# Two-layer transformer: feed-forward blocks, softmax and stick-breaking attention, layer norms

A Trainium2 kernel in raw Bass, and a series of changes to it. Each change is traced through the code, then its result is given.

Each of the two layers runs a feed-forward half, an attention mixer and a second feed-forward half, and each step ends in a residual layer norm. Weights arrive as units of 2048 columns per partition in four `raw` buffers. The scalar engine copies a unit into `w_hi`, the vector engine subtracts it to get `w_lo`, and the tensor engine multiplies both parts. The first two units come through `first`, together with the transposed input. Per-engine instruction streams are ordered by counting semaphores: `raw_loaded`, `hi_done`, `lo_done` and `unit_used` for weights, and `qk_copied`, `qk_ready`, `scores_done` and others for the attention pairs.

## The inputs

The reference program's inputs, by name, type and shape:

~~~text
x: float32 [1, 256, 1024]
w_qkv_a: float32 [1, 1024, 3072]
w_o_a: float32 [1, 1024, 1024]
rel_bias: float32 [257, 16]
w_qkv_b: float32 [1, 1024, 3072]
w_o_b: float32 [1, 1024, 1024]
ffn_w_gate: float32 [2, 2, 1024, 2816]
ffn_w_up: float32 [2, 2, 1024, 2816]
ffn_w_down: float32 [2, 2, 2816, 1024]
ln_g: float32 [2, 3, 1024]
ln_b: float32 [2, 3, 1024]
~~~

## The kernel

This version passes the check below. Parts that the changes do not touch are left out, as marked.

~~~python
from contextlib import ExitStack
import concourse.bass as bass
from concourse import mybir
F32 = mybir.dt.float32
F32R = mybir.dt.float32r
ALU = mybir.AluOpType
ACT = mybir.ActivationFunctionType
AX_X = mybir.AxisListType.X
P = 128
SEQ, D, FF, HEADS, HD = 256, 1024, 2816, 16, 64
DEPTH = 2
ROWS = SEQ // P
KD = D // P
KF = FF // P
HALF = D // 2
CHUNK_F = 256
CHUNKS = FF // CHUNK_F
CLIP = 128
ATT_CHUNK = 64
GROUP = 4
GROUPS = HEADS // GROUP
PAIRS = HEADS // 2
SCALE = HD ** -0.5
ALPHA = (2.0 * DEPTH) ** 0.25
EPS = 1e-5
MASKED = -1e30
EARLY = [(k // 4, k % 4, k % 4 + 1) for k in range(8)] + [(2, 0, 2), (2, 2, 4), (3, 0, 2), (3, 2, 4)]
WARM_UP = 7
FIRST_ROW = 2 * CHUNK_F + SEQ
TURN_BETWEEN = [(6, 0), (7, 1)]
TURN_BETWEEN_MIX = [(3, 0), (5, 1)]
HELD = 3
RAW = 4
SPLIT = 5
UNITS_FFN = 2 * CHUNKS + KF // 2
VPARTS = 2
UNITS_MIX = 2 * VPARTS + PAIRS + GROUPS
FFN_UNIT = [0, UNITS_FFN + UNITS_MIX, 2 * UNITS_FFN + UNITS_MIX, 3 * UNITS_FFN + 2 * UNITS_MIX]
MIX_UNIT = [UNITS_FFN, 3 * UNITS_FFN + UNITS_MIX]
UNITS = 4 * UNITS_FFN + 2 * UNITS_MIX
FFN_NORM = [0, 2, 3, 5]
MIX_NORM = [1, 4]
PIECES = [(0, 2), (2, 4), (4, 8)]
PARTS = len(PIECES)
QUARTER = D // 4
NORMS = 3 * DEPTH
NORM_UNIT = [MIX_UNIT[0], FFN_UNIT[1], FFN_UNIT[2], MIX_UNIT[1], FFN_UNIT[3], UNITS]
NORM_SCALE = [(2 * ALPHA, 4 * EPS), (ALPHA, EPS), (2 * ALPHA, 4 * EPS)] * DEPTH
MIX_ORDERS = [
    [("v", 0, 0), ("v", 0, 1), ("qk", 0), ("v", 1, 0), ("qk", 1), ("qk", 2), ("v", 1, 1), ("qk", 3),
     ("qk", 4), ("qk", 5), ("qk", 6), ("o", 0), ("qk", 7), ("o", 1), ("o", 2), ("o", 3)]] * DEPTH
RELEASED = [("v", 0, 0), ("v", 0, 1), ("qk", 0), ("qk", 1), ("qk", 2), ("qk", 3), ("qk", 4), ("v", 1, 0),
            ("qk", 5), ("v", 1, 1), ("qk", 6), ("qk", 7), ("o", 0), ("o", 1), ("o", 2), ("o", 3)]
FILL_FIRST = [("v", 0, (0, 1, 2, 3))]
FILL = [[("v", 0, (4, 5))], [("v", 0, (6, 7))], [("v", 1, (0, 1))], [("v", 1, (2, 3))], [("v", 1, (4, 5, 6, 7))],
        [("o", 0, 0, 0)], [("o", 1, 0, 0)],
        [("o", 0, 0, 1), ("o", 0, 1, 0), ("o", 0, 1, 1), ("o", 1, 0, 1), ("o", 2, 0, 0)]]
FILL_TURNED = [("o", 2, 0, 1)]
BEFORE_PAIRS = [[("v", 0, (0, 1, 2))], [("v", 0, (3,))]]
BETWEEN_QK = [[("v", 0, (4, 5, 6, 7))], [("v", 1, (2, 3, 4))], [("o", 0, 0, 0)]]
BEHIND_TURN = [[("v", 1, (0, 1))], [("v", 1, (5, 6, 7))], [("o", 1, 0, 0)]]
LAST_PAIRS = [[("o", 0, 0, 1), ("o", 0, 1, 0), ("o", 1, 0, 1), ("o", 2, 0, 0)], [("o", 2, 0, 1)], [("o", 0, 1, 1)]]
LAST_OUT = [("o", 1, 1, 0), ("o", 1, 1, 1), ("o", 2, 1, 0), ("o", 2, 1, 1), ("o", 3, 1, 0)]
V_COPIED = {1: 0, 4: 1}
FFN_SLOTS = [j % 4 for j in range(24)] + [4, 0, 1, 2, 3, 0, 4, 2, 3]
DOUBLE = (0, 1)
MIX_SLOTS = [[0, 1, 4, 2, 3, 0, 3, 4, 1, 0, 4, 1, 0, 2, 3, 4]] * DEPTH
SLOT = [slot for m in range(DEPTH) for part in (FFN_SLOTS, MIX_SLOTS[m], FFN_SLOTS) for slot in part]
assert len(SLOT) == UNITS and len(FFN_SLOTS) == UNITS_FFN
assert all(sorted(RELEASED) == sorted(order) and len(order) == UNITS_MIX for order in MIX_ORDERS)
def mix_unit(m, *unit):
    return MIX_UNIT[m] + MIX_ORDERS[m].index(unit)
def uses_done(n):
    for m, at in enumerate(MIX_UNIT):
        if at <= n < at + UNITS_MIX:
            return at + RELEASED.index(MIX_ORDERS[m][n - at]) + 1
    return n + 1
def former(n):
    return max((k for k in range(n) if SLOT[k] == SLOT[n]), default=None)
HI_EARLY = [7, 8, None, None, 12, 13, None, 16]
HI_LATE = [None, 9, 10, 11, None, 14, 15, 17]
LO_EARLY = [None, 8, None, None, 12, 13, None, 16]
LO_LATE = [7, 9, 10, 11, None, 14, 15, 17]
KEYS = 384
SPANS = [(256, 384), (0, 256)]
DIAG = 128
def build(nc, x_in, first_in, units, bias, ln_g, ln_b, table, out):
    with ExitStack() as ctx:
        def sb(name, shape, dt=F32):
            return ctx.enter_context(nc.sbuf_tensor(name, shape, dt))
        def sem(name):
            return ctx.enter_context(nc.semaphore(name))
# ... lines 93 to 103 left out
        room = [hT_at + KF * SEQ * 4, hT_at + 2 * KF * SEQ * 4]
        def in_hT(which, name, shape):
            size = 4 * shape[1] * shape[2]
            place[which] += size
            assert place[which] <= room[which]
            return nc.alloc_sbuf_tensor_at(name, shape, F32, offset=place[which] - size)
# ... lines 110 to 141 left out
        psum = ctx.enter_context(nc.psum_tensor("psum", [P, 8, 512], F32))
        GU = [[psum[:, 0, :], psum[:, 1, :]], [psum[:, 2, :], psum[:, 3, :]]]
        TILE = [psum[:, 2:4, :], psum[:, 0:2, :]]
        TURN = psum[:, 4, :]
        Y = [[psum[:, 5, :], psum[:, 6, :]], [psum[:, 7, :], psum[:, 3, :]]]
        def XT(piece):
            a, b = PIECES[piece]
            return psum[:, 4 + piece, 0:(b - a) * P]
        Y_MIX = [[psum[:, 7, :], psum[:, 2, :]], [psum[:, 3, :], psum[:, 1, :]]]
        QK = psum[:, 2:4, :]
        SCORES = [psum[:, 0:2, 0:KEYS], psum[:, 5:7, 0:KEYS]]
        HEADOUTS = psum[:, 4, :].rearrange("p (k n) -> p k n", k=2)
        HEADOUT = [psum[:, 4, p * SEQ:(p + 1) * SEQ] for p in range(2)]
        def V_ACC(part, r):
            return psum[:, r if part == 0 else 7, :]
        raw_loaded = [sem(f"raw_loaded{s}") for s in range(RAW)]
        hi_done, lo_done, unit_used = sem("hi_done"), sem("lo_done"), sem("unit_used")
        late_hi = sem("late_hi")
        early_loaded = [sem(f"early_loaded{i}") for i in range(len(EARLY))]
        first_x_loaded, half_loaded = sem("first_x_loaded"), sem("half_loaded")
        half_hi, half_lo = sem("half_hi"), sem("half_lo")
        early_hi, early_lo = sem("early_hi"), sem("early_lo")
        x_loaded = sem("x_loaded")
        norm_loaded = sem("norm_loaded")
        first_hi, first_lo = sem("first_hi"), sem("first_lo")
        xT_psum, xT_hi_done, xT_lo_done = sem("xT_psum"), sem("xT_hi_done"), sem("xT_lo_done")
        gu_done = sem("gu_done")
# ... lines 169 to 187 left out
        block = ctx.enter_context(nc.Block())
        def as_gu(t):
            return t.rearrange("p (k n) -> p k n", k=KD // 2) if isinstance(t, bass.AP) else as_gu(t[:])
        def as_qkv(t):
            return t[:].rearrange("p (k n) -> p k n", k=KD)
        def as_rows(t):
            return t.rearrange("p (k n) -> p k n", k=2) if isinstance(t, bass.AP) else as_rows(t[:])
        def early_part(i):
            n, a, b = EARLY[i]
            if n < 2:
                return first[:, i * FIRST_ROW:i * FIRST_ROW + 2 * CHUNK_F].rearrange("p (k n) -> p k n", k=1)
            return as_gu(raw[n])[:, a:b, :]
        def first_half(j):
            return first[:, j * CHUNK_F:(j + 1) * CHUNK_F].rearrange("p (w n) -> p w n", w=2)
        def split_half(t, j):
            block = as_gu(t)[:, 0, :].rearrange("p (w j n) -> p j w n", w=2, j=2)
            return block[:, j, :, :]
        def first_x(k):
            return first[:, k * FIRST_ROW + 2 * CHUNK_F:(k + 1) * FIRST_ROW]
        def first_block(k, a=0, b=FIRST_ROW):
            return first[:, k * FIRST_ROW + a:k * FIRST_ROW + b], first_in[k * P:(k + 1) * P, a:b]
        def loads(n):
            return n // RAW
        def steps(f, c, j):
            return c * 2 + (f * 2 * (CHUNKS - 1) + j + 1)
        def hT_count(f, c, j=1):
            return c * 2 + (f * (2 * CHUNKS - 1) + j + 1)
        def early_wait(eng, n, k, early, done):
            for i, piece in enumerate(EARLY):
                if piece[:2] == (n, k) and piece[2] < 4:
                    eng.wait_ge(early, sum(x[2] < 4 for x in EARLY[:i + 1]))
                elif piece[:2] == (n, k):
                    eng.wait_ge(done, n + 1)
        def wait_v(eng, m, part, r):
            if r == 0:
                eng.wait_ge(v_done, m * VPARTS + part + 1)
            else:
                eng.wait_ge(unit_used, uses_done(mix_unit(m, "v", part, 1)))
        @block.sync
        def _(sp):
            def slot_free(n):
                sp.wait_ge(lo_done, n - RAW + 1)
            def load_first():
                sp.dma_start(*first_block(0, 0, CHUNK_F)).then_inc(half_loaded, 16)
                for k in range(1, KD):
                    sp.dma_start(*first_block(k)).then_inc(early_loaded[k], 16)
            def load_unit(n):
                s = n % RAW
                if n >= RAW + 2:
                    slot_free(n)
                for half in range(2):
                    sp.dma_start(as_rows(raw[s])[:, half, :], as_rows(units[n - 2])[:, half, :]
                                 ).then_inc(raw_loaded[s] if n >= RAW else early_loaded[KD + 2 * (n - 2) + half], 16)
            load_first()
            for n in range(2, UNITS):
# ... lines 243 to 246 left out
            for half in range(2):
                sp.wait_ge(x_ready, before_last + 2 + half)
                cols = slice(half * HALF, (half + 1) * HALF)
                sp.dma_start(out[0, 0:P, cols], x[:, 0, cols]).then_inc(stored, 16)
            for q in range(4):
                sp.wait_ge(x_ready, before_last + PARTS + q + 1)
                cols = slice(q * QUARTER, (q + 1) * QUARTER)
                sp.dma_start(out[0, P:SEQ, cols], x[:, 1, cols]).then_inc(stored, 16)
            sp.wait_ge(stored, 6 * 16)
        @block.tensor
        def _(pe):
            def unit_ready(n):
                pe.wait_ge(lo_done, n + 1)
            def transpose_x(t, r, pieces):
                for piece in pieces:
# ... lines 262 to 269 left out
            def xT_ready(t, r, k):
                for piece, (a, _) in enumerate(PIECES):
                    if a == k:
                        pe.wait_ge(xT_lo_done, (ROWS * (t - 1) + r) * PARTS + piece + 1)
            def three(acc, st, mv, first, last):
                pe.matmul(acc, st[0], mv[0], start=first, stop=False)
                pe.matmul(acc, st[0], mv[1], start=False, stop=False)
                return pe.matmul(acc, st[1], mv[0], start=False, stop=last)
            def gate_up(r, par, slot, n, release, t=None, between=(), khs=(0, 1)):
                for kh in khs:
                    s = (slot + kh) % 4
# ... lines 281 to 292 left out
                    if release and kh == 0:
                        last.then_inc(unit_used, 1)
                return last
            def turn_hidden(h_wait):
                pe.wait_ge(hidden_done, h_wait)
                for j in range(2):
                    for r in range(ROWS):
                        last = pe.transpose(TURN[:, (2 * j + r) * P:(2 * j + r + 1) * P],
                                            hidden[:, r, j * P:(j + 1) * P], ident[:])
                last.then_inc(hT_psum, 1)
            def tile_pair(f, c, j, slot, n):
                if f == 0 or not (isinstance(c, int) and c == 1):
                    pe.wait_ge(summed, steps(f, c, j) - 2)
                for kh in range(2):
# ... lines 307 to 310 left out
                    for k in range(4):
                        kk = 4 * kh + k
                        if j == 0 and by_piece:
                            early_wait(pe, n + kh, k, early_lo, lo_done)
                        for which in range(2):
                            at = which * CHUNK_F + j * P
# ... lines 317 to 322 left out
                    if j == 1 and kh == 0:
                        last.then_inc(unit_used, 1)
                return last
            def first_tiles():
                def blocks(kk, js):
                    early_wait(pe, kk // 4, kk % 4, early_hi, hi_done)
                    pe.wait_ge(first_lo, kk + 1)
                    hi, lo = as_gu(w_hi[kk // 4])[:, kk % 4, :], as_gu(w_lo[kk // 4])[:, kk % 4, :]
                    for j in js:
                        for which in range(2):
                            at = which * CHUNK_F + j * P
                            pe.matmul(TILE[j][:, which, :], hi[:, at:at + P], xT[:, kk, :, :],
                                      start=kk == 0, stop=False)
                    early_wait(pe, kk // 4, kk % 4, early_lo, lo_done)
                    for j in js:
                        for which in range(2):
                            at = which * CHUNK_F + j * P
                            last = pe.matmul(TILE[j][:, which, 0:SEQ], lo[:, at:at + P], xT[:, kk, 0, :],
                                             start=False, stop=kk == KD - 1)
                    return last
                def first_blocks():
                    hi, lo = as_gu(w_hi[0])[:, 0, :], as_gu(w_lo[0])[:, 0, :]
                    pe.wait_ge(first_lo, 1)
                    for j in range(2):
                        if j == 0:
                            pe.wait_ge(half_hi, 1)
                        else:
                            early_wait(pe, 0, 0, early_hi, hi_done)
                        for which in range(2):
                            at = which * CHUNK_F + j * P
                            pe.matmul(TILE[j][:, which, :], hi[:, at:at + P], xT[:, 0, :, :], start=True, stop=False)
                        if j == 0:
                            pe.wait_ge(half_lo, 1)
                        else:
                            early_wait(pe, 0, 0, early_lo, lo_done)
                        for which in range(2):
                            at = which * CHUNK_F + j * P
                            pe.matmul(TILE[j][:, which, 0:SEQ], lo[:, at:at + P], xT[:, 0, 0, :],
                                      start=False, stop=False)
                first_blocks()
                for kk in range(1, 4):
                    last = blocks(kk, (0, 1))
                last.then_inc(unit_used, 1)
                for j, done in ((0, gu_done), (1, unit_used)):
                    for kk in range(4, KD):
                        last = blocks(kk, (j,))
                    last.then_inc(done, 1)
            def chunk_tiles(f, c, cc, n, between=None):
                tile_pair(f, c, 0, 2 * cc, n).then_inc(gu_done, 1)
                if between:
                    between()
                tile_pair(f, c, 1, 2 * cc, n).then_inc(unit_used, 1)
            def last_quarter(q, d, n, count):
                s = SLOT[n]
# ... lines 377 to 383 left out
                return last
            def half_block(r, half, d, n, count, ready=None, y=Y, kks=(0, 1)):
                s = SLOT[n]
                rows, cols = slice(r * P, (r + 1) * P), slice(half * HALF, (half + 1) * HALF)
# ... lines 388 to 395 left out
            def ffn_matmul(f, t, finish):
# ... lines 397 to 399 left out
                else:
                    gate_up(0, 0, 0, n0, False, t, TURN_BETWEEN).then_inc(gu_done, 1)
                    transpose_x(t, 1, (2,))
                    gate_up(1, 0, 0, n0, True, t).then_inc(unit_used, 1)
                chunk_tiles(f, 1, 1, n0 + 2, (lambda: turn_hidden((f * CHUNKS + 1) * ROWS)) if f > 0 else None)
                with pe.Fori(1, CHUNKS // 2) as i:
# ... lines 406 to 409 left out
                for d in range(count - HELD):
# ... lines 411 to 414 left out
                    for r in range(ROWS):
                        for half in range(2):
                            last = half_block(r, half, d, n0 + d, count)
                    last.then_inc(unit_used, 1)
                pe.wait_ge(hT_lo_done, hT_count(f, CHUNKS - 1))
                for r in range(ROWS):
                    for half in range(2):
                        if (t, r, half) == (NORMS - 1, 1, 1):
                            for q in (2, 3):
                                for d in range(count - HELD, count):
                                    last = last_quarter(q, d, n0 + d, count)
                                    if q == 3:
                                        last.then_inc(unit_used, 1)
                                if q == 2:
                                    last.then_inc(y_done, 1)
# ... lines 430 to 504 left out
            def turn_probs(m, pp):
                pe.wait_ge(probs_ready, m * PAIRS + pp + 1)
                pr = probs[pp % 2]
                for h in range(2):
                    for to, at in ((0, 2 * P), (P, 0), (2 * P, P)):
                        last = pe.transpose(SCORES[pp % 2][:, h, to:to + P], pr[:, h, at:at + P], ident[:])
                last.then_inc(probsT_psum, 1)
# ... lines 512 to 524 left out
            def fill(m, todo):
                if todo[0] == "v":
                    v_block(m, 1, todo[1], todo[2])
                else:
                    out_half(m, *todo[1:])
# ... lines 530 to 601 left out
        def _(act):
            def load_table(function):
                act.activation(unread[:], power[:], function)
            def hi_part(n, raw_slot, count, slot, before):
                act.wait_ge(raw_loaded[raw_slot], count * 32)
                if before is not None:
                    act.wait_ge(unit_used, before)
                act.activation(w_hi[slot][:], raw[raw_slot][:], ACT.Copy).then_inc(hi_done, 1)
            def hi_unit(n):
                if n < UNITS:
                    before = former(n)
                    hi_part(n, n % RAW, loads(n), SLOT[n], None if before is None else uses_done(before))
            def hi_half(j):
                act.wait_ge(half_loaded if j == 0 else early_loaded[0], 16)
                act.activation(split_half(w_hi[0], j), first_half(j),
                               ACT.Copy).then_inc(half_hi if j == 0 else early_hi, 1)
            def hi_late(m, n, half):
                s = SLOT[n]
                cols = slice(half * D, (half + 1) * D)
                if half == 0:
                    act.wait_ge(raw_loaded[n % RAW], loads(n) * 32)
                    act.wait_ge(unit_used, uses_done(former(n)))
                act.activation(w_hi[s][:, cols], raw[n % RAW][:, cols],
                               ACT.Copy).then_inc(late_hi if half == 0 else hi_done, 1)
            def hi_early(i):
                n, a, b = EARLY[i]
                act.wait_ge(early_loaded[i], 16)
                act.activation(as_gu(w_hi[n])[:, a:b, :], early_part(i),
                               ACT.Copy).then_inc(early_hi if b < 4 else hi_done, 1)
            def silu_first(f, r):
                if r == 0:
                    act.wait_ge(gu_done, f * CHUNKS + 1)
                else:
                    act.wait_ge(unit_used, FFN_UNIT[f] + 2)
                act.activation(gate_act[:, r, :], GU[0][r][:, 0:CHUNK_F], ACT.Silu).then_inc(silu_done, 1)
            def hT_hi_first(f):
                act.wait_ge(hT_psum, f)
                act.activation(hT_hi[:, 0:2, :], TURN.rearrange("p (k n) -> p k n", k=2),
                               ACT.Copy).then_inc(hT_hi_done, 1)
            def small_copy(f, c, j):
                if j == 0:
                    act.wait_ge(gu_done, c + (f * CHUNKS + 1))
                else:
                    act.wait_ge(unit_used, c * 2 + (FFN_UNIT[f] + 2))
                act.activation(both[:], TILE[j][:, :, SEQ:], ACT.Copy).then_inc(small_copied, 1)
            def silu_tile(f, c, j):
                act.wait_ge(summed, steps(f, c, j))
                act.activation(gate_act[:, 0, :], both[:, 0, :], ACT.Silu).then_inc(silu_done, 1)
            def hT_hi_tile(f, c, j):
                act.wait_ge(hidden_done, c * 2 + (f * CHUNKS * ROWS + j + 1))
                act.activation(hT_hi[:, bass.ds(c * 2 + j, 1), :], hiddenT[:].rearrange("p (k n) -> p k n", k=1),
                               ACT.Copy).then_inc(hT_hi_done, 1)
            def xT_hi_part(t, r, pieces=range(PARTS)):
                for piece in pieces:
                    a, b = PIECES[piece]
                    act.wait_ge(xT_psum, (ROWS * (t - 1) + r) * PARTS + piece + 1)
                    act.activation(xT_hi[:, a:b, r * P:(r + 1) * P],
                                   XT(piece).rearrange("p (k n) -> p k n", n=P), ACT.Copy).then_inc(xT_hi_done, 1)
            def ffn_scalar(f, t):
                n0 = FFN_UNIT[f]
# ... lines 662 to 709 left out
            def copy_v(m, part, r):
                wait_v(act, m, part, r)
                act.activation(v[:, r, part * HALF:(part + 1) * HALF], V_ACC(part, r), ACT.Copy).then_inc(v_copied, 1)
            def qk_copy(m, pp):
                act.wait_ge(unit_used, uses_done(mix_unit(m, "qk", pp)))
                if m * PAIRS + pp > 0:
                    act.wait_ge(qk_ready, m * PAIRS + pp)
                act.activation(both[:], QK[:, :, SEQ:], ACT.Copy).then_inc(qk_copied, 1)
            def exps(m, pp):
                par = pp % 2
                for h in range(2):
                    for r, (a, b) in enumerate(SPANS):
                        j = 2 * h + r
                        act.wait_ge(biased_done, 4 * pp + j + 1)
                        act.activation(probs[par][:, h, a:b], probs[par][:, h, a:b], ACT.Exp,
                                       bias=neg_top[:, par, j:j + 1], scale=-1.0,
                                       accum_out=total[:, par, j:j + 1]).then_inc(exp_done, 1)
            def sigmoids(m, pp):
                act.wait_ge(scores_done, m * PAIRS + pp + 1)
                if pp >= 2:
                    act.wait_ge(probs_ready, m * PAIRS + pp - 1)
                act.activation(stick[pp % 2][:], SCORES[pp % 2], ACT.Sigmoid, scale=-SCALE).then_inc(sigmoid_done, 1)
                if pp >= 2:
                    act.wait_ge(probsT_psum, m * PAIRS + pp - 1)
                act.activation(probs[pp % 2][:], SCORES[pp % 2], ACT.Sigmoid, scale=SCALE).then_inc(sigmoid_done, 1)
            def probsT_copy(m, pp):
                act.wait_ge(probsT_psum, m * PAIRS + pp + 1)
                if m * PAIRS + pp > 1:
                    act.wait_ge(headout_done, m * PAIRS + pp - 1)
                act.activation(probsT[pp % 2][:], SCORES[pp % 2], ACT.Copy).then_inc(probsT_done, 1)
            def headout_hi_two(m, pp):
                act.wait_ge(headout_done, m * PAIRS + pp + 2)
                act.activation(hT_hi[:, pp:pp + 2, :], HEADOUTS, ACT.Copy).then_inc(headout_hi, 2)
            def headout_hi_part(m, pp):
                act.wait_ge(headout_done, m * PAIRS + pp + 1)
                act.activation(hT_hi[:, pp, :], HEADOUT[pp % 2], ACT.Copy).then_inc(headout_hi, 1)
# ... lines 746 to 769 left out
            def weights_by_two(m, n0):
# ... lines 771 to 808 left out
                weights(m, 6)
                weights(m, 7)
                hi_unit(n0 + 16)
                probsT_copy(m, 6)
                probsT_copy(m, 7)
                headout_hi_part(m, 6)
                hi_late(m, n0 + 17, 0)
                headout_hi_part(m, 7)
                hi_late(m, n0 + 17, 1)
            def mixer_scalar(m, t):
                n0 = MIX_UNIT[m]
                hi_unit(n0 + 2)
                xT_hi_part(t, 1)
                copy_v(m, 0, 0)
                hi_unit(n0 + 3)
                load_table(ACT.Exp if m % 2 == 0 else ACT.Sigmoid)
                copy_v(m, 0, 1)
                (weights_by_two if m in DOUBLE else weights_by_one)(m, n0)
                load_table(ACT.Silu)
            def xT_first(piece):
                act.wait_ge(first_x_loaded if piece == 0 else early_loaded[piece], 16)
                act.activation(xT_hi[:, piece, :], first_x(piece), ACT.Copy).then_inc(first_hi, 1)
            act.dma_start(*first_block(0, 2 * CHUNK_F)).then_inc(first_x_loaded, 16)
            act.dma_start(*first_block(0, CHUNK_F, 2 * CHUNK_F)).then_inc(early_loaded[0], 16)
            act.wait_ge(const_ready, 1)
            load_table(ACT.Silu)
            for k in range(KD):
                xT_first(k)
                if k == 0:
                    hi_half(0)
                    hi_half(1)
                else:
                    hi_early(k)
            for m in range(DEPTH):
                ffn_scalar(2 * m, 3 * m)
                xT_hi_part(3 * m + 1, 0)
                mixer_scalar(m, 3 * m + 1)
# ... lines 846 to 850 left out
        def _(dve):
            def lo_part(n, raw_slot, slot):
                dve.wait_ge(hi_done, n + 1)
                dve.tensor_tensor(w_lo[slot][:], raw[raw_slot][:], w_hi[slot][:], ALU.subtract).then_inc(lo_done, 1)
            def lo_unit(n):
                if n < UNITS:
                    lo_part(n, n % RAW, SLOT[n])
            def lo_half(j):
                dve.wait_ge(half_hi if j == 0 else early_hi, 1)
                dve.tensor_tensor(split_half(w_lo[0], j), first_half(j), split_half(w_hi[0], j),
                                  ALU.subtract).then_inc(half_lo if j == 0 else early_lo, 1)
            def lo_late(m, n, half):
                s = SLOT[n]
                cols = slice(half * D, (half + 1) * D)
                if half == 0:
                    dve.wait_ge(late_hi, m + 1)
                else:
                    dve.wait_ge(hi_done, n + 1)
                last = dve.tensor_tensor(w_lo[s][:, cols], raw[n % RAW][:, cols], w_hi[s][:, cols], ALU.subtract)
                if half == 1:
                    last.then_inc(lo_done, 1)
            def lo_early(i):
                n, a, b = EARLY[i]
                early_wait(dve, n, a, early_hi, hi_done)
                dve.tensor_tensor(as_gu(w_lo[n])[:, a:b, :], early_part(i), as_gu(w_hi[n])[:, a:b, :],
                                  ALU.subtract).then_inc(early_lo if b < 4 else lo_done, 1)
            def hidden_rows(f, r):
                dve.wait_ge(silu_done, f * CHUNKS * ROWS + r + 1)
                dve.tensor_tensor(hidden[:, r, :], GU[0][r][:, CHUNK_F:], gate_act[:, r, :],
                                  ALU.mult).then_inc(hidden_done, 1)
            def hT_lo_first(f):
                dve.wait_ge(hT_hi_done, hT_count(f, 0))
                dve.tensor_tensor(hT_lo[:, 0:2, :], TURN.rearrange("p (k n) -> p k n", k=2),
                                  hT_hi[:, 0:2, :], ALU.subtract).then_inc(hT_lo_done, 1)
            def add_small(f, c, j):
                dve.wait_ge(small_copied, steps(f, c, j))
                dve.tensor_tensor(both[:], TILE[j][:, :, 0:SEQ], both[:], ALU.add).then_inc(summed, 1)
            def hidden_tile(f, c, j):
                dve.wait_ge(silu_done, c * 2 + (f * CHUNKS * ROWS + j + 1))
                dve.tensor_tensor(hiddenT[:], both[:, 1, :], gate_act[:, 0, :], ALU.mult).then_inc(hidden_done, 1)
            def hT_lo_tile(f, c, j):
                dve.wait_ge(hT_hi_done, hT_count(f, c, j))
                at = bass.ds(c * 2 + j, 1)
                dve.tensor_tensor(hT_lo[:, at, :], hiddenT[:].rearrange("p (k n) -> p k n", k=1), hT_hi[:, at, :],
                                  ALU.subtract).then_inc(hT_lo_done, 1)
            def xT_lo_part(t, r, pieces=range(PARTS)):
                for piece in pieces:
                    a, b = PIECES[piece]
                    dve.wait_ge(xT_hi_done, (ROWS * (t - 1) + r) * PARTS + piece + 1)
                    dst = (slice(None), slice(a, b), slice(r * P, (r + 1) * P))
                    dve.tensor_tensor(xT_lo[dst], XT(piece).rearrange("p (k n) -> p k n", n=P), xT_hi[dst],
                                      ALU.subtract).then_inc(xT_lo_done, 1)
            def norm(l, r, split_too=False):
                scale, eps = NORM_SCALE[l]
                at = ROWS * l + r
                if at == 0:
                    dve.wait_ge(x_loaded, 16)
                halves = [slice(half * HALF, (half + 1) * HALF) for half in range(2)]
                for half, cols in enumerate(halves):
                    if r == 1 and half == 1:
                        dve.wait_ge(unit_used, NORM_UNIT[l])
                    else:
                        dve.wait_ge(y_done, 3 * l + 2 * r + half + 1)
                    dve.scalar_tensor_tensor(x[:, r, cols], x[:, r, cols], scale,
                                             (Y_MIX if l in MIX_NORM else Y)[r][half],
                                             ALU.mult, ALU.add).then_inc(resid_done, 1)
                    dve.wait_ge(resid_done, 2 * at + half + 1)
                    dve.bn_stats(stats[:, half, :], x[:, r, cols]).then_inc(stats_done, 1)
                    if split_too and half == (1 if l in MIX_NORM else 0):
                        xT_lo_part(l + 1, 0, (2,))
                dve.wait_ge(stats_done, 2 * at + 2)
                dve.bn_aggr(mean_var[:], stats[:].rearrange("p a b -> p (a b)")).then_inc(mean_done, 1)
                dve.wait_ge(mean_done, at + 1)
                dve.tensor_scalar(var_eps[:], mean_var[:, 1:2], eps, None, ALU.add).then_inc(eps_done, 1)
                dve.wait_ge(norm_loaded, 32 * (l + 1))
                pieces = [slice(a * P, b * P) for a, b in PIECES]
                def gained(piece):
                    cols = pieces[piece]
                    dve.scalar_tensor_tensor(x[:, r, cols], x[:, r, cols], mean_var[:, 0:1], gain[:, cols],
                                             ALU.subtract, ALU.mult).then_inc(gained_done, 1)
                def finished(piece):
                    cols = pieces[piece]
                    if piece == 0:
                        dve.wait_ge(rstd_done, at + 1)
                    dve.wait_ge(gained_done, PARTS * at + piece + 1)
                    dve.scalar_tensor_tensor(x[:, r, cols], x[:, r, cols], rstd[:, 0:1], shift[:, cols],
                                             ALU.mult, ALU.add).then_inc(x_ready, 1)
                gained(0)
                gained(1)
                finished(0)
                finished(1)
                gained(2)
                if split_too:
                    xT_lo_part(l + 1, r, (0,))
                finished(2)
                if split_too:
                    xT_lo_part(l + 1, r, (1, 2))
# ... lines 948 to 969 left out
                def gained(q):
                    dve.scalar_tensor_tensor(x[:, r, quarters[q]], x[:, r, quarters[q]], mean_var[:, 0:1],
                                             gain[:, quarters[q]], ALU.subtract, ALU.mult).then_inc(gained_done, 1)
                def finished(q):
                    if q == 0:
                        dve.wait_ge(rstd_done, at + 1)
                    dve.wait_ge(gained_done, PARTS * at + q + 1)
                    dve.scalar_tensor_tensor(x[:, r, quarters[q]], x[:, r, quarters[q]], rstd[:, 0:1],
                                             shift[:, quarters[q]], ALU.mult, ALU.add).then_inc(x_ready, 1)
# ... lines 979 to 1049 left out
            def normalise(m, pp):
# ... lines 1051 to 1059 left out
                last.then_inc(probs_ready, 1)
            def sticks(m, pp, between=None):
                dve.wait_ge(masked_done, 2 * pp + 1)
                st = stick[pp % 2]
                for h in range(2):
                    dve.tensor_tensor_scan(st[:, h, ::-1], st[:, h, ::-1], restart[:, ::-1], 1.0,
                                           ALU.mult, ALU.max).then_inc(stick_done, 1)
                    if h == 0 and between:
                        between()
            def break_sticks(m, pp):
                dve.wait_ge(masked_done, 2 * pp + 2)
                dve.wait_ge(stick_done, 2 * pp + 2)
                dve.tensor_tensor(probs[pp % 2][:, :, 0:KEYS - 1], probs[pp % 2][:, :, 0:KEYS - 1],
                                  stick[pp % 2][:, :, 1:KEYS], ALU.mult).then_inc(probs_ready, 1)
            def qk_add(m, pp):
                dve.wait_ge(qk_copied, m * PAIRS + pp + 1)
                if pp >= 2:
                    dve.wait_ge(scores_done, m * PAIRS + pp - 1)
                dve.tensor_tensor(qkT[pp % 2][:], QK[:, :, 0:SEQ], both[:], ALU.add).then_inc(qk_ready, 1)
            def headout_lo_two(m, pp):
                dve.wait_ge(headout_hi, m * PAIRS + pp + 2)
                dve.tensor_tensor(hT_lo[:, pp:pp + 2, :], HEADOUTS, hT_hi[:, pp:pp + 2, :],
                                  ALU.subtract).then_inc(headout_lo, 2)
            def headout_lo_part(m, pp):
                dve.wait_ge(headout_hi, m * PAIRS + pp + 1)
                dve.tensor_tensor(hT_lo[:, pp, :], HEADOUT[pp % 2], hT_hi[:, pp, :],
                                  ALU.subtract).then_inc(headout_lo, 1)
            def pairs_by_one(m, n0):
                qk_add(m, 0)
# ... lines 1089 to 1106 left out
            def pairs_by_two(m, n0):
# ... lines 1108 to 1111 left out
                qk_add(m, 0)
                lo_unit(n0 + 5)
                qk_add(m, 1)
                lo_unit(n0 + 6)
                for c in range(PAIRS // 2):
                    a, b = 2 * c, 2 * c + 1
                    if 0 < c < PAIRS // 2 - 1 + m:
                        headout_lo_two(m, a - 2)
                    if c == 0 and m % 2 == 1:
                        lo_unit(n0 + 7)
                    first(m, a)
                    if c == 0 and m % 2 == 1:
                        qk_add(m, 2)
                    if m == 0 and c == PAIRS // 2 - 1:
                        headout_lo_two(m, a - 2)
                    if m % 2 == 0:
                        first(m, b)
                    else:
                        second(m, a)
                    if c == 0 and m % 2 == 0:
                        lo_unit(n0 + 7)
                    if m % 2 == 0:
                        if c == 0:
                            qk_add(m, 2)
                        second(m, a)
                        second(m, b)
                    else:
                        first(m, b, (lambda: qk_add(m, a + 2)) if 0 < c and b + 1 < PAIRS else None)
                        second(m, b)
                    if c == 0:
                        lo_unit(n0 + 8)
                        lo_unit(n0 + 9)
                        qk_add(m, 3)
                        lo_unit(n0 + 10)
# ... lines 1146 to 1155 left out
                        qk_add(m, 7)
                        lo_unit(n0 + 14)
                lo_unit(n0 + 15)
                headout_lo_part(m, 6)
                lo_unit(n0 + 16)
                headout_lo_part(m, 7)
                lo_late(m, n0 + 17, 0)
            def mixer_vector(m, t):
                n0 = MIX_UNIT[m]
                norm(t - 1, 1, split_too=True)
                for n in range(n0 + 2, n0 + (5 if m in DOUBLE else 6)):
                    lo_unit(n)
                (pairs_by_two if m in DOUBLE else pairs_by_one)(m, n0)
                norm(t, 0)
                if m in DOUBLE:
                    lo_late(m, n0 + 17, 1)
            def xT_first(piece):
                dve.wait_ge(first_hi, piece + 1)
                dve.tensor_tensor(xT_lo[:, piece, :], first_x(piece), xT_hi[:, piece, :],
                                  ALU.subtract).then_inc(first_lo, 1)
            dve.memset(hiddenT[:], 0.0).then_inc(zeroed, 1)
            for k in range(KD):
                xT_first(k)
                if k == 0:
                    lo_half(0)
                    lo_half(1)
                else:
                    lo_early(k)
            for m in range(DEPTH):
                ffn_vector(2 * m, 3 * m)
                xT_lo_part(3 * m + 1, 0, (0, 1))
                mixer_vector(m, 3 * m + 1)
# ... lines 1188 to 1193 left out
        def _(pool):
            def load_norm(l):
                for dst, src in ((gain, ln_g), (shift, ln_b)):
                    row = src[l // 3, l % 3:l % 3 + 1, :]
                    pool.dma_start(dst[:], row.to_broadcast([P, D])).then_inc(norm_loaded, 16)
            def norm(l, r):
                at = ROWS * l + r
                pool.wait_ge(eps_done, at + 1)
                pool.tensor_tensor(rstd[:], var_eps[:], power[:], ALU.pow).then_inc(rstd_done, 1)
            def load_rel(pp):
                for row, col in ((0, ATT_CHUNK), (ATT_CHUNK, 0)):
                    src = bass.AP(tensor=table.tensor, offset=2 * pp * 3 * P + 1 + row + col,
                                  ap=[[1, ATT_CHUNK], [3 * P, 2], [1, 2 * P - col]])
                    pool.dma_start(rel[pp % 2][row:row + ATT_CHUNK, :, col:], src).then_inc(rel_loaded[pp % 2], 16)
# ... lines 1208 to 1216 left out
            for p in range(2):
                pool.memset(rel[p][0:ATT_CHUNK, :, 0:ATT_CHUNK], MASKED).then_inc(const_set, 1)
            pool.wait_ge(lo_done, RAW)
            pool.dma_start(tab_row[:], bias).then_inc(tab_loaded, 16)
            pool.wait_ge(tab_loaded, 16)
            pool.tensor_scalar(tab_row[:], tab_row[:], 1 / SCALE, None, ALU.mult).then_inc(tab_scaled, 1)
            pool.wait_ge(tab_scaled, 1)
            pool.dma_start(table, tab_row[:]).then_inc(tab_stored, 16)
# ... lines 1225 to 1246 left out
def kernel(x, w_qkv_a, w_o_a, rel_bias, w_qkv_b, w_o_b, ffn_w_gate, ffn_w_up, ffn_w_down, ln_g, ln_b):
# ... lines 1248 to 1250 left out
    def gate_up(f):
        w = np.stack([ffn_w_gate[f // 2, f % 2], ffn_w_up[f // 2, f % 2]])
        w = w.reshape(2, 2, KD // 2, P, CHUNKS, CHUNK_F)
        return w.transpose(4, 1, 3, 2, 0, 5).reshape(2 * CHUNKS, P, 2048)
    def rows(w):
        return w.reshape(-1, 2, P, D).transpose(0, 2, 1, 3).reshape(-1, P, 2048)
# ... lines 1257 to 1271 left out
    def ffn(f):
        return np.concatenate([gate_up(f), rows(ffn_w_down[f // 2, f % 2])])
# ... lines 1274 to 1282 left out
    t = {name[3:]: nc.dram_tensor(name, a.shape, F32, kind="ExternalInput").ap() for name, a in arrays.items()}
    table = nc.dram_tensor("bias_by_distance", (HEADS, 3 * P), F32, kind="Internal").ap()
    out = nc.dram_tensor("out", (1, SEQ, D), F32, kind="ExternalOutput").ap()
# ... lines 1286 to 1288 left out
~~~

## The check

Each version is built for the chip and then run in the instruction-level simulator with its race detector on. The run must end, and the outputs must be finite and agree with the reference within bounds. A version can fail by a data race (a PSUM bank conflict among them), a semaphore race, a deadlock, NaN or inf, wrong values, a read of memory that it has not written, or a refusal by the build. The simulator fills memory that was never written with NaN and refuses most reads of bytes that still belong to an earlier tile.

## Change 1, to the kernel above

This one passes the check and is taken as given; some later changes start from it.

~~~diff
--- before.py
+++ after.py
@@ -25,7 +25,7 @@
 EPS = 1e-5
 MASKED = -1e30
 EARLY = [(k // 4, k % 4, k % 4 + 1) for k in range(8)] + [(2, 0, 2), (2, 2, 4), (3, 0, 2), (3, 2, 4)]
-WARM_UP = 7
+WARM_UP = 5
 FIRST_ROW = 2 * CHUNK_F + SEQ
 TURN_BETWEEN = [(6, 0), (7, 1)]
 TURN_BETWEEN_MIX = [(3, 0), (5, 1)]
@@ -159,7 +159,6 @@
         late_hi = sem("late_hi")
         early_loaded = [sem(f"early_loaded{i}") for i in range(len(EARLY))]
         first_x_loaded, half_loaded = sem("first_x_loaded"), sem("half_loaded")
-        half_hi, half_lo = sem("half_hi"), sem("half_lo")
         early_hi, early_lo = sem("early_hi"), sem("early_lo")
         x_loaded = sem("x_loaded")
         norm_loaded = sem("norm_loaded")
@@ -197,11 +196,10 @@
             if n < 2:
                 return first[:, i * FIRST_ROW:i * FIRST_ROW + 2 * CHUNK_F].rearrange("p (k n) -> p k n", k=1)
             return as_gu(raw[n])[:, a:b, :]
-        def first_half(j):
+        def first_half(j=0):
             return first[:, j * CHUNK_F:(j + 1) * CHUNK_F].rearrange("p (w n) -> p w n", w=2)
-        def split_half(t, j):
-            block = as_gu(t)[:, 0, :].rearrange("p (w j n) -> p j w n", w=2, j=2)
-            return block[:, j, :, :]
+        def second_half(t):
+            return as_gu(t)[:, 0, :].rearrange("p (w j n) -> p j w n", w=2, j=2)[:, 1, :, :]
         def first_x(k):
             return first[:, k * FIRST_ROW + 2 * CHUNK_F:(k + 1) * FIRST_ROW]
         def first_block(k, a=0, b=FIRST_ROW):
@@ -331,6 +329,11 @@
                     for j in js:
                         for which in range(2):
                             at = which * CHUNK_F + j * P
+                            if (kk, j) == (1, 0):
+                                for part in range(2):
+                                    pe.matmul(TILE[0][:, which, part * SEQ:(part + 1) * SEQ], hi[:, at:at + P],
+                                              xT[:, 1, part, :], start=False, stop=False)
+                                continue
                             pe.matmul(TILE[j][:, which, :], hi[:, at:at + P], xT[:, kk, :, :],
                                       start=kk == 0, stop=False)
                     early_wait(pe, kk // 4, kk % 4, early_lo, lo_done)
@@ -341,24 +344,12 @@
                                              start=False, stop=kk == KD - 1)
                     return last
                 def first_blocks():
-                    hi, lo = as_gu(w_hi[0])[:, 0, :], as_gu(w_lo[0])[:, 0, :]
-                    pe.wait_ge(first_lo, 1)
-                    for j in range(2):
-                        if j == 0:
-                            pe.wait_ge(half_hi, 1)
-                        else:
-                            early_wait(pe, 0, 0, early_hi, hi_done)
-                        for which in range(2):
-                            at = which * CHUNK_F + j * P
-                            pe.matmul(TILE[j][:, which, :], hi[:, at:at + P], xT[:, 0, :, :], start=True, stop=False)
-                        if j == 0:
-                            pe.wait_ge(half_lo, 1)
-                        else:
-                            early_wait(pe, 0, 0, early_lo, lo_done)
-                        for which in range(2):
-                            at = which * CHUNK_F + j * P
-                            pe.matmul(TILE[j][:, which, 0:SEQ], lo[:, at:at + P], xT[:, 0, 0, :],
-                                      start=False, stop=False)
+                    pe.wait_ge(half_loaded, 16)
+                    pe.wait_ge(first_x_loaded, 16)
+                    for which in range(2):
+                        pe.matmul(TILE[0][:, which, 0:SEQ], first_half()[:, which, :], first_x(0),
+                                  start=True, stop=False)
+                    blocks(0, (1,))
                 first_blocks()
                 for kk in range(1, 4):
                     last = blocks(kk, (0, 1))
@@ -611,10 +602,9 @@
                 if n < UNITS:
                     before = former(n)
                     hi_part(n, n % RAW, loads(n), SLOT[n], None if before is None else uses_done(before))
-            def hi_half(j):
-                act.wait_ge(half_loaded if j == 0 else early_loaded[0], 16)
-                act.activation(split_half(w_hi[0], j), first_half(j),
-                               ACT.Copy).then_inc(half_hi if j == 0 else early_hi, 1)
+            def hi_half():
+                act.wait_ge(early_loaded[0], 16)
+                act.activation(second_half(w_hi[0]), first_half(1), ACT.Copy).then_inc(early_hi, 1)
             def hi_late(m, n, half):
                 s = SLOT[n]
                 cols = slice(half * D, (half + 1) * D)
@@ -835,8 +825,7 @@
             for k in range(KD):
                 xT_first(k)
                 if k == 0:
-                    hi_half(0)
-                    hi_half(1)
+                    hi_half()
                 else:
                     hi_early(k)
             for m in range(DEPTH):
@@ -855,10 +844,10 @@
             def lo_unit(n):
                 if n < UNITS:
                     lo_part(n, n % RAW, SLOT[n])
-            def lo_half(j):
-                dve.wait_ge(half_hi if j == 0 else early_hi, 1)
-                dve.tensor_tensor(split_half(w_lo[0], j), first_half(j), split_half(w_hi[0], j),
-                                  ALU.subtract).then_inc(half_lo if j == 0 else early_lo, 1)
+            def lo_half():
+                dve.wait_ge(early_hi, 1)
+                dve.tensor_tensor(second_half(w_lo[0]), first_half(1), second_half(w_hi[0]),
+                                  ALU.subtract).then_inc(early_lo, 1)
             def lo_late(m, n, half):
                 s = SLOT[n]
                 cols = slice(half * D, (half + 1) * D)
@@ -1177,8 +1166,7 @@
             for k in range(KD):
                 xT_first(k)
                 if k == 0:
-                    lo_half(0)
-                    lo_half(1)
+                    lo_half()
                 else:
                     lo_early(k)
             for m in range(DEPTH):
~~~

## Change 2, on top of change 1

~~~diff
--- before.py
+++ after.py
@@ -1125,7 +1125,7 @@
                         second(m, a)
                         second(m, b)
                     else:
-                        first(m, b, (lambda: qk_add(m, a + 2)) if 0 < c and b + 1 < PAIRS else None)
+                        first(m, b, (lambda: qk_add(m, a + 2)) if b + 1 < PAIRS else None)
                         second(m, b)
                     if c == 0:
                         lo_unit(n0 + 8)
@@ -1148,7 +1148,6 @@
                 headout_lo_part(m, 6)
                 lo_unit(n0 + 16)
                 headout_lo_part(m, 7)
-                lo_late(m, n0 + 17, 0)
             def mixer_vector(m, t):
                 n0 = MIX_UNIT[m]
                 norm(t - 1, 1, split_too=True)
~~~

The `0 < c` condition on the `qk_add` passed into `first(m, b, ...)` is dropped, and the call `lo_late(m, n0 + 17, 0)` is removed. Two things are to be checked: whether both column halves of `w_lo` for unit `n0 + 17` are written before its `lo_done` increment, and whether `qk_add` runs exactly once per pair so that `qk_ready` counts pairs.

`lo_late` subtracts one column half per call. `half == 0` covers columns 0 to 1023; `half == 1` covers the rest and raises `lo_done`. Only `lo_late(m, n0 + 17, 1)` is still issued. Unit `n0 + 17` has slot 1, formerly held by `("o", 0)`, so the first 1024 columns of `w_lo[1]` keep that unit's remainder when `lo_done` reaches `n0 + 18`. This gives wrong products by ordered accesses, visible only when outputs are compared.

For `m == 1`, `c == 0` the code already calls `qk_add(m, 2)` behind `first(m, a)`. The lambda, now passed with `a == 0` too, calls `qk_add(1, 2)` again from `sticks`, behind the scan of `h == 0`. Both adds write `qkT[0]`. The second awaits only `qk_copied >= 11` and `scores_done >= 9`, which the first had passed. In between, `break_sticks(1, 0)` awaits `stick_done >= 2`, raised by scans older than the first add. The vector engine never awaits `qk_ready` there, so the two writes are unordered. This clash comes in the second mixer, ahead of any comparison.

Verdict: it fails with a data race.

Result: the version failed with a data race.

~~~text
RaceCondition: Single-core race (core 0)
WRITE(qkT0_50) without proper synchronization with prior op WRITE(qkT0_50) which is DVE instruction #574, but this WRITE is only synchronized with DVE instructions through #573.
Prior Instruction I-6922 : DVE TensorTensor wait:S[scores_done]>=9 out=[dt.float32@qkT0_50_set:[[512, 128], [1, 512]]] in=[dt.float32@psum_set+1024:[[4096, 128], [512, 2], [1, 256]], dt.float32@both_set:[[512, 128], [1, 512]]] op=AluOpType.add  update:S[qk_ready]++1
Current Instruction I-6930 : DVE TensorTensor wait:S[scores_done]>=9 out=[dt.float32@qkT0_50_set:[[512, 128], [1, 512]]] in=[dt.float32@psum_set+1024:[[4096, 128], [512, 2], [1, 256]], dt.float32@both_set:[[512, 128], [1, 512]]] op=AluOpType.add  update:S[qk_ready]++1
~~~

## Change 3, on top of change 1

~~~diff
--- before.py
+++ after.py
@@ -1104,20 +1104,16 @@
                 lo_unit(n0 + 6)
                 for c in range(PAIRS // 2):
                     a, b = 2 * c, 2 * c + 1
-                    if 0 < c < PAIRS // 2 - 1 + m:
+                    if 0 < c < PAIRS // 2 - 1:
                         headout_lo_two(m, a - 2)
-                    if c == 0 and m % 2 == 1:
-                        lo_unit(n0 + 7)
                     first(m, a)
-                    if c == 0 and m % 2 == 1:
-                        qk_add(m, 2)
-                    if m == 0 and c == PAIRS // 2 - 1:
+                    if c == PAIRS // 2 - 1:
                         headout_lo_two(m, a - 2)
                     if m % 2 == 0:
                         first(m, b)
                     else:
                         second(m, a)
-                    if c == 0 and m % 2 == 0:
+                    if c == 0:
                         lo_unit(n0 + 7)
                     if m % 2 == 0:
                         if c == 0:
~~~

In `pairs_by_two`, the odd-`m` calls of `lo_unit(n0 + 7)` and `qk_add(m, 2)` around `first(m, a)` go, `lo_unit(n0 + 7)` follows for every `m`, and the last `headout_lo_two` moves behind `first(m, a)`. Two things are to be checked: whether `qk_add(1, 2)` is still issued before anything waits on its `qk_ready`, and whether the later `lo_unit(n0 + 7)` leaves no circular wait.

For `m == 1`, `c == 0` the version it starts from called `qk_add(m, 2)` behind `first(m, a)`. In what remains, the other `qk_add(m, 2)` stands under `m % 2 == 0`, and the lambda requires `0 < c`. So the vector engine issues `qk_add(1, 0)`, `qk_add(1, 1)` and then `qk_add(1, 3)`; pair 2 is not added before pair 3.

After two adds of this mixer `qk_ready` is 8 + 2 = 10. `qk_add(1, 3)` awaits `qk_copied >= 12`. The twelfth increment belongs to `qk_copy(1, 3)`, and that copy cannot pass `act.wait_ge(qk_ready, m * PAIRS + pp)`, which is 11. The eleventh `qk_ready` could come only from `qk_add(1, 3)` itself, behind its own wait. The vector engine waits for that copy, and the copy for the vector engine.

The moved `lo_unit(n0 + 7)` awaits `hi_done >= n0 + 8`. Behind that stand slot 4's release by `("qk", 0)`, `unit_used >= n0 + 3`, and a raw load that needs `lo_done >= n0 + 4`. Both counts are reached before the loop and ask nothing of pair 2. The circle at `qk_ready` is a deadlock.

Verdict: it deadlocks.

Result: the version deadlocked.

~~~text
DeadlockException: Deadlock detected!
simulate(): machine quiescent with 40 timeline(s) still parked — deadlock:
  core 0 I-3522: parked on DeviceAcquire { device: Engine { engine: PE, component: WAIT_STAGE }, role: OTHER, parts: DeviceParts { mask: 65535, mode: 0 } }
  core 0 I-3522: parked on SemWait { wait: SyncWait { sync_type: semaphore, id: 150, ant_name: Some("qk_ready"), wait_mode: sem_ge_imm, wait_value: Some(11), wait_reg: None }, receive_overhead_ns: 29 }
  core 0 I-3523: parked on DeviceAcquire { device: Engine { engine: PE, component: WAIT_STAGE }, role: OTHER, parts: DeviceParts { mask: 65535, mode: 0 } }
  core 0 I-3524: parked on DeviceAcquire { device: Engine { engine: PE, component: WAIT_STAGE }, role: OTHER, parts: DeviceParts { mask: 65535, mode: 0 } }
[cut]
~~~

## Change 4, to the kernel above

~~~diff
--- before.py
+++ after.py
@@ -1159,7 +1159,6 @@
                 headout_lo_part(m, 6)
                 lo_unit(n0 + 16)
                 headout_lo_part(m, 7)
-                lo_late(m, n0 + 17, 0)
             def mixer_vector(m, t):
                 n0 = MIX_UNIT[m]
                 norm(t - 1, 1, split_too=True)
@@ -1168,7 +1167,7 @@
                 (pairs_by_two if m in DOUBLE else pairs_by_one)(m, n0)
                 norm(t, 0)
                 if m in DOUBLE:
-                    lo_late(m, n0 + 17, 1)
+                    lo_unit(n0 + 17)
             def xT_first(piece):
                 dve.wait_ge(first_hi, piece + 1)
                 dve.tensor_tensor(xT_lo[:, piece, :], first_x(piece), xT_hi[:, piece, :],
~~~

The vector engine now computes `w_lo` of unit `n0 + 17` in one `lo_unit` call behind `norm(t, 0)` instead of two `lo_late` halves around it, while the scalar engine keeps `hi_late`. Two things are to be checked: whether the `hi_done` count that `lo_unit` awaits covers both halves of `w_hi`, and whether nothing `norm(t, 0)` awaits depends on that unit's `lo_done`.

`hi_late` writes columns 0 to 1023 of `w_hi[1]` and raises `late_hi`. Then, behind `headout_hi_part(m, 7)`, it writes columns 1024 to 2047 and raises `hi_done`. `lo_unit(n0 + 17)` awaits `hi_done >= n0 + 18`, the increment of the second half. The Trainium skill's PSUM page calls ScalarE's queue strict FIFO and says that engine-attached increments fire on completion, so this count covers both halves. The slot's release, `unit_used >= n0 + 13` for `("o", 0)`, was awaited by the first half. Unit `n0 + 21`, next in the same `raw` buffer, is loaded at `lo_done >= n0 + 18`, which this subtraction itself raises.

`norm(t, 0)` awaits `y_done`, `norm_loaded`, `rstd_done` and the vector engine's own counts. In the kernel above, `lo_done` for this unit was raised by `lo_late(m, n0 + 17, 1)`, which also stood behind `norm(t, 0)`. The increment keeps its place, so whatever feeds `y_done` or `rstd_done` gets by without it as before. `hi_late` awaits only `raw_loaded` and `unit_used`, so dropping the early subtraction holds up no scalar instruction.

Verdict: it passes the check.

Result: the version passed the check.
